# A change to a kernel

A Trainium2 kernel in Tile. Each change is traced through the code before it is run; then its result is given, and at the end why.

## The inputs

From the reference program:

~~~python
D_MODEL = 1024
BATCH = 1
SEQ = 2048
DEPTH = 1
HEAD_DIM = 64
A_HEADS = D_MODEL // 128
B_HEADS = D_MODEL // 256
C_HEADS = D_MODEL // 256
A_DIM = A_HEADS * HEAD_DIM
B_DIM = B_HEADS * HEAD_DIM
C_DIM = C_HEADS * HEAD_DIM
D_MIX = A_DIM + B_DIM + C_DIM
IN_SPLITS = (A_DIM, A_DIM, A_DIM, A_HEADS, 2 * B_DIM, B_DIM, B_HEADS, B_HEADS, B_DIM, C_DIM, C_DIM, C_DIM, C_DIM)
IN_WIDTH = 3 * A_DIM + A_HEADS + 4 * B_DIM + 2 * B_HEADS + 4 * C_DIM
Q_BLOCK = 128
MLSTM_CHUNK = 64
HGRN_CHUNK = 16
MLSTM_CONV = 4
FFN_CONV = 3
D_FF = ((8 * D_MODEL // 3 + 255) // 256) * 256
EPS = 1e-6
kernel_name = "hymba_fox_mlstm_hgrn2_trunk"
_drawn_inputs = setup_inputs
def setup_inputs(seed: int = 0) -> dict:
    key = jax.random.key(seed)
    ks = jax.random.split(key, 16)
    f32 = jnp.float32
    nrm = lambda k, shape, s: jax.random.normal(k, shape, f32) * s
    gate_offsets = jnp.concatenate([
        jnp.zeros((3 * A_DIM,), f32), jnp.linspace(1.0, 4.0, A_HEADS, dtype=f32),
        jnp.zeros((3 * B_DIM + B_HEADS,), f32), jnp.linspace(3.0, 6.0, B_HEADS, dtype=f32),
        jnp.zeros((B_DIM + 4 * C_DIM,), f32)])
    return {
        "x": nrm(ks[0], (BATCH, SEQ, D_MODEL), 1.0),
        "lb_logits": nrm(ks[1], (DEPTH, C_DIM), 0.5),
        "norm_mix_g": 1.0 + nrm(ks[2], (DEPTH, D_MODEL), 0.02),
        "w_in": nrm(ks[3], (DEPTH, D_MODEL, IN_WIDTH), D_MODEL ** -0.5),
        "b_in": nrm(ks[4], (DEPTH, IN_WIDTH), 0.02) + gate_offsets,
        "a_q_g": 1.0 + nrm(ks[5], (DEPTH, HEAD_DIM), 0.02),
        "a_k_g": 1.0 + nrm(ks[6], (DEPTH, HEAD_DIM), 0.02),
        "b_conv_w": nrm(ks[7], (DEPTH, MLSTM_CONV, 2 * B_DIM), MLSTM_CONV ** -0.5),
        "out_g": 1.0 + nrm(ks[8], (DEPTH, D_MIX), 0.02),
        "w_out": nrm(ks[9], (DEPTH, D_MIX, D_MODEL), D_MIX ** -0.5),
        "norm_ffn_g": 1.0 + nrm(ks[10], (DEPTH, D_MODEL), 0.02),
        "w_up": nrm(ks[11], (DEPTH, D_MODEL, 2 * D_FF), D_MODEL ** -0.5),
        "ffn_conv_w": nrm(ks[12], (DEPTH, FFN_CONV, 2 * D_FF), FFN_CONV ** -0.5),
        "ffn_conv_b": nrm(ks[13], (DEPTH, 2 * D_FF), 0.02),
        "w_down": nrm(ks[14], (DEPTH, D_FF, D_MODEL), D_FF ** -0.5),
    }
def setup_inputs(seed=0):
    import zlib
    import numpy as np
    out = dict(_drawn_inputs(seed))
    spreads = {}
    factors = {'a_q_g': 5.271, 'a_k_g': 5.204, 'out_g': 4.353, 'norm_ffn_g': 4.767, 'ffn_conv_b': 4.729}
    for name, (base, spread) in spreads.items():
        noise = np.random.default_rng([zlib.crc32(name.encode()), seed]).standard_normal(out[name].shape)
        drawn = base * np.exp(spread * noise) if base else spread * noise
        out[name] = __import__('jax').numpy.asarray(drawn.astype(out[name].dtype))
    for name, factor in factors.items():
        out[name] = (out[name] * factor).astype(out[name].dtype)
    return out
~~~

## The kernel

This version passes the check below. Parts that the changes do not touch are left out, as marked.

~~~python
from contextlib import ExitStack
import numpy as np
import concourse.bass as bass
import concourse.tile as tile
from concourse import mybir
from concourse._compat import with_exitstack
F32 = mybir.dt.float32
F32R = mybir.dt.float32r
BF16 = mybir.dt.bfloat16
U8 = mybir.dt.uint8
I32 = mybir.dt.int32
AF = mybir.ActivationFunctionType
ALU = mybir.AluOpType
AX = mybir.AxisListType
PSUM = bass.MemoryType.PSUM
DRAM = bass.MemoryType.DRAM
P = 128
T = 2048
D = 1024
DT = D // P
HD = 64
AH = 8
BH = 4
CH = 4
DFF = 2816
NP = DFF // P
BLK = 512
NBLK = T // BLK
# ... lines 29 to 37 stand in the diff
    "bo ci cg bv b0 b1 c0 c1 k0 k1 q0 q1 v0 v1",
    "bo ci cg bv b0 b1 c0 c1 v1 v0 k0 q0 k1 q1",
)
OFF_AQ, OFF_AK, OFF_AV, OFF_AF = 0, 512, 1024, 1536
OFF_BQK, OFF_BV, OFF_BI, OFF_BF, OFF_BO = 1544, 2056, 2312, 2316, 2320
OFF_CQ, OFF_CF, OFF_CI, OFF_CG = 2576, 2832, 3088, 3344
def shape_consts():
    i = np.arange(P)
    ident = np.eye(P, dtype=np.float32)
    mnat = np.where(i[None, :] > i[:, None], np.float32(NEG), np.float32(0)).astype(np.float32)
    mtr = np.where(i[None, :] < i[:, None], np.float32(NEG), np.float32(0)).astype(np.float32)
# ... lines 49 to 51 left out
    while h < P:
        m = (s // (2 * h) == t // (2 * h)) & ((s // h) % 2 == 0)
        masks.append(m[:, (i // h) % 2 == 1])
# ... lines 55 to 58 left out
    for h in range(BH):
        sel8[h::BH, h] = 1.0
        sel2[h, h // 2, (h % 2) * HD : (h % 2 + 1) * HD] = 1.0
    return {
        "ident": ident,
        "mnat": mnat,
        "mtr": mtr,
# ... lines 66 to 68 left out
    }
class K:
    def __init__(self, ctx, tc, a, out):
        self.ctx, self.tc, self.nc, self.a, self.out = ctx, tc, tc.nc, a, out
        self.n = 0
        self.ready = {}
    def nm(self, s):
        self.n += 1
        return f"{s}_{self.n}"
    def t(self, pool, shape, dt=F32, tag=None, bufs=None):
# ... lines 79 to 84 stand in the diff
    h = k.t(pool, shp, tag=tag + "h")
    u = k.t(pool, shp, tag=tag + "u")
    nc.vector.tensor_scalar(out=ms, in0=ss, scalar1=1.0 / n, scalar2=EPS * epsf, op0=ALU.mult, op1=ALU.add)
    nc.vector.tensor_scalar(out=h, in0=ss, scalar1=-0.5 / n, scalar2=-0.5 * EPS * epsf, op0=ALU.mult, op1=ALU.add)
    nc.vector.tensor_scalar(
# ... lines 90 to 101 stand in the diff
    xn = k.t(pool, [P, D], tag="xn")
    nc.scalar.activation(xn, x, AF.Square, accum_out=ss)
    rstd = k.t(pool, [P, 1], tag="nrs")
    rms_scale(k, pool, rstd, ss, D, 1.0, "n")
    nc.vector.scalar_tensor_tensor(xn, x, rstd, gb, op0=ALU.mult, op1=ALU.mult)
    to_T(k, psum, ptag, xn, hi, lo, tok)
def norms_to_T(k, pool, psum, ptag, xs, gb, hi, lo, tok):
    nc = k.nc
    n = len(xs)
    ss = k.t(pool, [P, 4], tag="nss")[:, 0:n]
    for i, x in enumerate(xs):
        t = tok + i * P
        nc.scalar.activation(
            lo[:, :, t : t + P], x.rearrange("p (a t) -> p a t", t=P), AF.Square, accum_out=ss[:, i : i + 1]
        )
    rstd = k.t(pool, [P, 4], tag="nrs")[:, 0:n]
    rms_scale(k, pool, rstd, ss, D, 1.0, f"n{n}")
    for i, x in enumerate(xs):
        nc.vector.scalar_tensor_tensor(x, x, rstd[:, i : i + 1], gb, op0=ALU.mult, op1=ALU.mult)
        to_T(k, psum, ptag, x, hi, lo, tok + i * P)
def to_T(k, psum, ptag, xn, hi, lo, tok):
    nc = k.nc
    for q in range(2):
        ps = k.t(psum, [P, 4, P], tag=ptag, bufs=2)
        for j in range(4):
            dt = 4 * q + j
            nc.tensor.transpose(ps[:, j, :], xn[:, dt * P : (dt + 1) * P], k.ident)
        h = hi[:, 4 * q : 4 * q + 4, tok : tok + P]
        nc.scalar.activation(h, ps, AF.Copy)
        nc.vector.tensor_tensor(lo[:, 4 * q : 4 * q + 4, tok : tok + P], ps, h.bitcast(F32), op=ALU.subtract)
def load_split(k, wp, src, tag="w", n=2):
    nc = k.nc
    width = src.shape[1]
    hi = k.t(wp, [P, DT, width], F32R, tag=tag + "hi")
    lo = k.t(wp, [P, DT, width], F32R, tag=tag + "lo")
    for q in range(0, DT, n):
        raw = k.t(wp, [P, n, width], tag=tag + "raw")
        nc.sync.dma_start(raw, src[q * P : (q + n) * P, :].rearrange("(dt p) c -> p dt c", p=P))
        h = hi[:, q : q + n, :]
        nc.scalar.activation(h, raw, AF.Copy)
        nc.gpsimd.tensor_tensor(lo[:, q : q + n, :], raw, h.bitcast(F32), op=ALU.subtract)
    return hi, lo
def mm3(nc, out, lhs, rhs, n, lsl, rsl):
    for i in range(n):
        for j, (a, b) in enumerate(((0, 0), (0, 1), (1, 0))):
            nc.tensor.matmul(out, lsl(lhs[a], i), rsl(rhs[b], i), start=(i == 0 and j == 0), stop=(i == n - 1 and j == 2))
def z_norm(k, hf, b, pz, psum, xbufs):
    hi = k.t(pz, [P, DT, BLK], F32R, tag="hhi")
    lo = k.t(pz, [P, DT, BLK], F32R, tag="hlo")
    n = 1 if hf == b == 0 else sum(bufs for _, _, bufs in xbufs)
    for t in range(0, 4, n):
        xs = []
        for tt in range(t, t + n):
            t0 = hf * HALF + b * BLK + tt * P
            xp, tag, bufs = xbufs[tt % len(xbufs)]
            x = k.t(xp, [P, D], tag=tag, bufs=bufs)
            k.nc.sync.dma_start(x, k.a["x"][0, t0 : t0 + P, :])
            if t0 == 0:
                k.nc.sync.dma_start(k.gmix, k.a["norm_mix_g"][0:1, :].broadcast_to([P, D]))
            xs.append(x)
        norms_to_T(k, pz, psum, "t", xs, k.gmix, hi, lo, t * P)
    return hi, lo
def z_groups(k, hf, pz, wp, psum, xbufs):
    nc = k.nc
    hts = [z_norm(k, hf, 0, pz, psum, xbufs[0])]
    yield
    w_in, b_in = k.a["w_in"][0], k.a["b_in"][0]
    def nat_mm(ps, w, b, tt):
        mm3(nc, ps, hts[b], w, DT, lambda x, i: x[:, i, tt * P : (tt + 1) * P], lambda x, i: x[:, i, :])
    def ct_group(off, dst, r0, c):
        w = load_split(k, wp, w_in[:, off : off + 256], n=4)
        for b in range(2):
            for ct in range(2):
                ps = k.t(psum, [P, BLK], tag="w")
                mm3(nc, ps, w, hts[b], DT, lambda x, i: x[:, i, ct * P : (ct + 1) * P], lambda x, i: x[:, i, :])
                st = k.t(pz, [P, BLK], tag="z", bufs=3)
                nc.scalar.activation(st, ps, AF.Identity, bias=k.col[:, c + ct : c + ct + 1])
                t0 = hf * HALF + b * BLK
                nc.scalar.dma_start(dst[r0 + ct * P : r0 + (ct + 1) * P, t0 : t0 + BLK], st)
                yield ct == 1
    def nat_group(off, kind, g):
# ... lines 183 to 187 left out
        for b in range(2):
# ... lines 189 to 191 left out
            for tp in range(2):
                t0 = hf * HALF + b * BLK + tp * 2 * P
# ... lines 194 to 220 left out
                elif kind[0] == "v":
                    z4 = z.rearrange("p tt (h d) -> p tt h d", d=HD)
                    for tt in range(2):
# ... lines 224 to 226 left out
                        nc.scalar.activation(v[:, :, 0:64], z4[:, tt], AF.Copy)
                        nc.gpsimd.tensor_tensor(
                            v[:, :, 65:129], z4[:, tt], v[:, :, 0:64].bitcast(F32), op=ALU.subtract
                        )
                        nc.sync.dma_start(
                            k.s_v[t0 + tt * P : t0 + (tt + 1) * P, 4 * g : 4 * g + 4, :], v.bitcast(F32)
                        )
                else:
                    if tp == 0:
                        zs, ss = [], k.t(pz, [P, 16], tag="ss")
                    zs.append((z, qk_squares(k, pz, z, ss[:, 8 * tp : 8 * tp + 8]), t0))
                    if tp == 1:
                        qk_norm_T(k, pz, psum, zs, ss, kind, g)
                if gated and tp == 1:
                    pr = k.t(psum, [36, BLK], tag="w")
                    for tt in range(4):
                        nc.tensor.transpose(pr[:, tt * P : (tt + 1) * P], pg[:, tt, :], k.ident)
                    (gates_a if kind == "va" else gates_b)(k, pz, pr, hf * 2 + b)
                yield tp == 1
    groups = {
# ... lines 247 to 252 left out
        "c0": ct_group(OFF_CQ, k.s_c, 0, 4),
# ... lines 254 to 256 left out
        "q0": nat_group(OFF_AQ, "q", 0),
# ... lines 258 to 261 left out
    order = ORDER[hf].split()
    order = order[:2] * 2 + [g for g in order[2:-2] for _ in range(2)] + order[-2:] * 2
    for n, i in enumerate(order):
        if n == 2:
            hts.append(z_norm(k, hf, 1, pz, psum, xbufs[1]))
        for end in groups[i]:
            if end:
                k.ready[i] = k.ready.get(i, 0) + 1
            yield
            if end:
                break
def qk_squares(k, pz, z, ss):
    nc = k.nc
    hi = k.t(pz, [P, 2, 2 * P], F32R, tag="h", bufs=3)
    sq = hi.bitcast(F32).rearrange("p c (a d) -> p (c a) d", d=HD)
    nc.scalar.activation(sq, z.rearrange("p tt (h d) -> p (tt h) d", d=HD), AF.Square)
    nc.vector.tensor_reduce(ss, sq, axis=AX.X, op=ALU.add)
    return hi
def qk_norm_T(k, pz, psum, zs, ss, kind, g):
    nc = k.nc
    rstd = k.t(pz, [P, 16], tag="rstd")
    rms_scale(k, pz, rstd, ss, HD, 1.0, "h")
    gcol = k.gq if kind == "q" else k.gk
    dhi, dlo = (k.s_qh, k.s_ql) if kind == "q" else (k.s_kh, k.s_kl)
    for n, (z, hi, t0) in enumerate(zs):
        z8 = z.rearrange("p tt (h d) -> p (tt h) d", d=HD)
        r8 = rstd[:, 8 * n : 8 * n + 8].unsqueeze(2).broadcast_to([P, 8, HD])
        nc.gpsimd.tensor_tensor(z8, z8, r8, op=ALU.mult)
        ps = k.t(psum, [P, 2, 2 * P], tag="t", bufs=2)
        for c in range(2):
            for tt in range(2):
                nc.tensor.transpose(
                    ps[:, c, tt * P : (tt + 1) * P],
                    z[:, tt, c * P : (c + 1) * P],
                    k.ident,
                )
        lo = k.t(pz, [P, 2, 2 * P], F32R, tag="l", bufs=2)
# ... lines 299 to 305 stand in the diff
    nc = k.nc
    n = z.shape[0]
    nc.vector.scalar_tensor_tensor(lf, z, -1.0, z, op0=ALU.mult, op1=ALU.max)
    nc.scalar.activation(lf, lf, AF.Tanh, scale=0.5)
    nc.scalar.activation(lf, lf, AF.Ln, scale=0.5, bias=k.half[0:n])
    nc.vector.scalar_tensor_tensor(lf, z, 0.0, lf, op0=ALU.min, op1=ALU.add)
def gates_a(k, pz, pr, blk):
    nc = k.nc
    A = slice(0, AH)
# ... lines 315 to 317 left out
    nc.scalar.activation(z[A], pr[A], AF.Copy)
# ... lines 319 to 322 left out
    nc.vector.scalar_tensor_tensor(fl[A], cs[A], -1.0, fc[A].bitcast(F32), op0=ALU.mult, op1=ALU.subtract)
    bs = slice(blk * BLK, (blk + 1) * BLK)
    nc.sync.dma_start(k.s_fc[:, 0, bs], fc[A].bitcast(F32))
    nc.sync.dma_start(k.s_fc[:, 1, bs], fl[A].bitcast(F32))
def gates_b(k, pz, pr, blk):
    nc = k.nc
    G, F = slice(0, 4), slice(32, 36)
# ... lines 330 to 334 left out
    nc.scalar.activation(z[0:36], pr[0:36], AF.Copy)
# ... lines 336 to 339 left out
    nc.vector.tensor_tensor(aa[G], z[G], bb[G], op=ALU.subtract)
# ... lines 341 to 353 left out
    rows = g(4)
    ah, al, mh, ml = rows.bitcast(F32R)[G], z.bitcast(F32R)[F], lf.bitcast(F32R)[F], bb.bitcast(F32R)[F]
    nc.vector.tensor_copy(ah, aa[G])
    nc.vector.tensor_tensor(al, aa[G], rows[G], op=ALU.subtract)
    w = lf
    nc.vector.tensor_tensor(ch4(w)[G], mp[G].unsqueeze(2).broadcast_to([4, 4, P]), mm4[G], op=ALU.subtract)
    nc.scalar.activation(rows[32:36], w[G], AF.Exp)
    nc.vector.tensor_tensor(aa4[G], aa4[G], mm4[G, :, P - 1 : P].broadcast_to([4, 4, P]), op=ALU.subtract)
    nc.scalar.activation(rows[64:68], aa[G], AF.Exp)
    nc.vector.tensor_tensor(bb[G], bb[G], mm[G], op=ALU.add)
    nc.scalar.activation(rows[96:100], bb[G], AF.Exp, scale=-1.0)
    nc.vector.tensor_copy(mm[F], mm[G])
    nc.vector.tensor_copy(mh, mm[F])
    nc.vector.tensor_tensor(ml, mm[F], lf[F], op=ALU.subtract)
    for i, x in enumerate((rows[G], z[F], lf[F], bb[F], rows[32:36], rows[64:68], rows[96:100])):
        nc.sync.dma_start(k.s_rows[blk, 4 * i : 4 * i + 4], x)
def phase_b(k, blk, pb, psum):
    nc = k.nc
    t0 = blk * BLK
    qk = k.t(pb, [P, 4, BLK], tag="b_qk")
    for ct in range(4):
# ... lines 375 to 385 left out
        nc.scalar.activation(th, y, AF.Tanh, scale=0.5)
# ... lines 387 to 396 left out
    rows = k.t(pb, [72, BLK], F32R, tag="rows")
# ... lines 398 to 401 left out
    pt = k.t(psum, [P, 4, 12], tag="b")
# ... lines 403 to 433 left out
        nc.tensor.matmul(pe, k.identb, k.mtr.unsqueeze(1).broadcast_to([P, 4, P]), start=False, stop=True)
# ... lines 435 to 439 left out
        ps = [k.t(psum, [P, 2, P], tag="b") for _ in range(2)]
# ... lines 441 to 493 left out
    sq = qk[:, 2:4, :].rearrange("p a (n d) -> p (a n) d", d=HD)
    nc.sync.dma_start(gate, k.s_n[t0 : t0 + BLK, 256:512].rearrange("(tt p) c -> p tt c", p=P))
    nc.scalar.activation(gate, gate, AF.Tanh, scale=0.5)
# ... lines 497 to 499 left out
    num = nd16[:, :, 0:64]
    finish_heads(k, pb, num, r, gate, 1.0, t0, 512, sq, sq)
def finish_heads(k, pb, num, r, gate, epsf, t0, col, sq, out):
    nc = k.nc
    nc.scalar.activation(sq, num, AF.Square)
    ss = k.t(pb, [P, 16], tag="f_ss")
    nc.vector.tensor_reduce(ss, sq, axis=AX.X, op=ALU.add)
    if r is not None:
        nc.vector.tensor_tensor(ss, ss, r, op=ALU.mult)
        nc.vector.tensor_tensor(ss, ss, r, op=ALU.mult)
# ... lines 510 to 513 left out
    nc.vector.tensor_tensor(out, num, s.unsqueeze(2).broadcast_to([P, 16, HD]), op=ALU.mult)
# ... lines 515 to 519 left out
def phase_c(k, blk, pb, psum):
    nc = k.nc
    t0 = blk * BLK
# ... lines 523 to 525 left out
    for j in range(2):
# ... lines 527 to 530 left out
        nc.scalar.activation(th, th, AF.Tanh, scale=0.5)
# ... lines 532 to 540 left out
        nc.scalar.activation(qt, zq, AF.Tanh, scale=0.5)
        q = k.q2
        att = k.t(pb, [P, 4, 2, P], tag="att")
# ... lines 544 to 565 left out
        yield
        for (r, i), eng in zip(heads, engs):
            eng.tensor_tensor(q[r, :, i, :], q[r, :, i, :], chunks(tot[r]), op=ALU.mult)
        h, lv = 1, 0
        while h < P:
# ... lines 571 to 573 left out
            rk = slice(0, P - h if h >= 32 else P)
            ps = k.t(psum, [P, 8, HD], tag="b")
# ... lines 576 to 583 left out
            nc.vector.copy_predicated(
                second(att[rk].rearrange("p c i t -> p (c i) t")),
                k.cmask[rk, lv, :].rearrange("p (n h) -> p n h", h=h).unsqueeze(1).broadcast_to([rk.stop, 8, nb, h]),
                ps[rk].rearrange("p m (n h) -> p m n h", h=h),
            )
            yield
            t4 = tot.rearrange("p (c n two) -> p c n two", c=4, two=2)
            k4 = kk.rearrange("p (c n two h) -> p c n two h", c=4, two=2, h=h)[:, :, :, 0, :]
            for (r, i), eng in zip(heads, engs):
                q4 = second(q[r, :, i, :])
                eng.tensor_tensor(q4, q4, t4[r, :, :, 0:1].broadcast_to([HD, 4, nb, h]), op=ALU.mult)
            engs[2].tensor_tensor(k4, k4, t4[:, :, :, 1:2].broadcast_to([P, 4, nb, h]), op=ALU.mult)
# ... lines 596 to 601 left out
        for c in range(4):
            yield
            cs = slice(c * P, (c + 1) * P)
            po = k.t(psum, [P, 2, HD], tag="b")
            for i in range(2):
                vh = v[:, c, (2 * j + i) * HD : (2 * j + i + 1) * HD]
                nc.tensor.matmul(po[:, i, :], att[:, c, i, :], vh, start=True, stop=False)
                nc.tensor.matmul(po[:, i, :], q[:, c, i, :], k.cstate[:, j, :], start=False, stop=True)
            nc.scalar.activation(oc[:, c, j], po, AF.Copy)
            pk = k.t(psum, [P, P], tag="b")
            nc.tensor.transpose(pk, kk[:, cs], k.ident)
            kn = k.t(pb, [P, P], tag="c_kn")
            nc.scalar.activation(kn, pk, AF.Copy)
            pu = k.t(psum, [P, P], tag="b")
            nc.tensor.matmul(pu, kn, v[:, c, j * P : (j + 1) * P], start=True, stop=True)
            for i in range(2):
                r = slice(i * HD, (i + 1) * HD)
                nc.vector.scalar_tensor_tensor(
# ... lines 620 to 622 left out
                    pu[r, i * HD : (i + 1) * HD],
                    op0=ALU.mult,
                    op1=ALU.add,
                )
    gate = k.t(pb, [P, 4, 256], tag="p4", bufs=2)
    for c in range(0, 4, 2):
        gz = k.t(pb, [P, 2, 256], tag="ld", bufs=2)
        gc = gate[:, c : c + 2, :]
        nc.sync.dma_start(gz, k.s_n[t0 + c * P : t0 + (c + 2) * P, 768:1024].rearrange("(tt p) c -> p tt c", p=P))
        nc.scalar.activation(gc, gz, AF.Tanh, scale=0.5)
        nc.vector.scalar_tensor_tensor(gc, gc, 1.0, gz, op0=ALU.add, op1=ALU.mult)
    nc.gpsimd.tensor_tensor(gate, gate, k.gbc[:, 256:512].unsqueeze(1).broadcast_to([P, 4, 256]), op=ALU.mult)
# ... lines 635 to 648 stand in the diff
    ld(KB[64:68], k.s_one[6:10])
    ld(KB[68:70], k.s_fc[h])
    ld(QA[0:64], k.s_qh[r])
    ld(QA[64:128], k.s_ql[r])
# ... lines 653 to 689 stand in the diff
    d = max(j - 4 * qb, 0)
# ... lines 691 to 787 stand in the diff
    order = [8 * hf + 4 * s + c for hf in range(2) for c in range(4) for s in range(2)]
    x2s = {}
    def load(i):
        y = k.t(py, [P, D], tag="yin", bufs=1)
        nc.sync.dma_start(y, k.s_y[i * P : (i + 1) * P, :])
        yh = k.t(py, [P, DT, P], F32R, tag="yh")
        yl = k.t(py, [P, DT, P], F32R, tag="yl")
        for q in range(2):
            ps = k.t(pst[q], [P, 4, P], tag="ty", bufs=1)
            for j in range(4):
                ct = 4 * q + j
                nc.tensor.transpose(ps[:, j, :], y[:, ct * P : (ct + 1) * P], k.ident)
            qs = slice(4 * q, 4 * q + 4)
            nc.scalar.activation(yh[:, qs, :], ps, AF.Copy)
            nc.vector.tensor_tensor(yl[:, qs, :], ps, yh[:, qs, :].bitcast(F32), op=ALU.subtract)
        return yh, yl
    def norm(i):
        hf, s, c = i // 8, i // 4 % 2, slice(i % 4 * P, (i % 4 + 1) * P)
        x = x2s.pop(i)
        ss = k.t(po, [P, 1], tag="nss")
        xn = k.t(po, [P, D], tag="xn", bufs=1)
        nc.scalar.activation(xn, x, AF.Square, accum_out=ss)
        rstd = k.t(po, [P, 1], tag="nrs")
        rms_scale(k, po, rstd, ss, D, 1.0, "n")
        nc.vector.scalar_tensor_tensor(xn, x, rstd, k.gffn, op0=ALU.mult, op1=ALU.mult)
        for q in range(2):
            ps = k.t(psn, [P, 4, P], tag="tn", bufs=2)
            for j in range(4):
                dt = 4 * q + j
                nc.tensor.transpose(ps[:, j, :], xn[:, dt * P : (dt + 1) * P], k.ident)
            pc = k.t(po, [P, 4, P], tag="pc", bufs=2)
            nc.scalar.activation(pc, ps, AF.Copy)
            nc.sync.dma_start(k.s_h[hf, q, s, :, :, c], pc)
        nc.sync.dma_start(k.s_x2[i * P : (i + 1) * P, :], x)
    y = load(order[0])
    for n, i in enumerate(order):
        x2 = x2s[i] = k.t(po, [P, D], tag="x2", bufs=2)
        nc.sync.dma_start(x2, a["x"][0, i * P : (i + 1) * P, :])
        ynext = load(order[n + 1]) if n + 1 < len(order) else None
        for m in range(2):
            ps = k.t(psw[n % 2], [P, BLK], tag="w", bufs=2)
            ns = slice(m * BLK, (m + 1) * BLK)
# ... lines 830 to 837 left out
def h_tiles(k, fx, names):
    for n in names.split():
        k.hp[n] = tuple(fx.tile([P, 4, BLK], F32R, tag=n + x, name=n + x) for x in "hl")
def h_split(k, n, dt, x, eng):
    h, lo = k.hp[n]
    k.nc.scalar.activation(h[:, dt, :], x, AF.Copy)
    eng.tensor_tensor(lo[:, dt, :], x, h[:, dt, :].bitcast(F32), op=ALU.subtract)
def h_unit(k, hf, part, dt):
# ... lines 846 to 848 left out
    def raw(q, s):
# ... lines 850 to 852 left out
    def sub(x, y):
        t = tmp()
        nc.vector.tensor_tensor(t, x, y, op=ALU.subtract)
        return t
    r12, r22 = raw(0, 1), raw(1, 1)
# ... lines 858 to 875 left out
def up_first(k):
    nc = k.nc
    raws = {}
    for n, q, ct in (("a11", 0, 0), ("a12", 1, 0), ("a22", 1, NP)):
        t = raws[n] = k.t(k.hpool, [P, 4, P], tag="w")
        src = k.a["w_up"][0][q * BLK : (q + 1) * BLK, ct * P : (ct + 1) * P]
# ... lines 882 to 890 left out
def up_blocks(k, fw, p, names):
    nc = k.nc
    def raw(q, ct):
        t = k.t(fw, [P, 4, P], tag="w")
        src = k.a["w_up"][0][q * BLK : (q + 1) * BLK, ct * P : (ct + 1) * P]
# ... lines 896 to 919 left out
    def product(ps, w, n, start=True):
# ... lines 921 to 935 left out
        nc.scalar.activation(u, ps, AF.Identity, scale=cw(2), bias=cw(3))
# ... lines 937 to 945 left out
    held = None
# ... lines 947 to 1012 left out
def ffn_down(k, hf, fw):
    nc = k.nc
    first = {}
# ... lines 1016 to 1019 left out
    def load_g(n, j):
        h, lo = (k.t(fw, [P, BLK], F32R, tag="w") for _ in range(2))
        raw = lo.bitcast(F32)
        nc.sync.dma_start(raw, k.s_g[hf, n, j])
        return raw, h, lo
    def load_w(n, j):
        h, lo = (k.t(fw, [P, BLK], F32R, tag="w") for _ in range(2))
        if n < 4:
            raw = lo.bitcast(F32)
            nc.sync.dma_start(raw, k.s_w[n, j])
        else:
            raw = k.t(fw, [P, BLK], tag="w")
# ... lines 1032 to 1037 left out
    steps = [(n, j) for n in range(7) for j in range(nj)]
    raws, ready = {}, {}
    def loads(i):
        n, j = steps[i]
        raws[i] = load_g(prods[n][0], j), load_w(prods[n][1], j)
# ... lines 1043 to 1068 left out
    def tt(o, x, y, op=ALU.add):
        nc.vector.tensor_tensor(o, x, y, op=op)
    st = {}
# ... lines 1072 to 1088 left out
    def store(n, i):
        if n in where:
            nc.sync.dma_start(quarter(out_at, *where[n])[:, i, :], st["x1" if n == 1 else "x"][i])
    side = {}
# ... lines 1093 to 1095 left out
        side[65] = lambda: up_first(k)
    later = {}
    tail = 3 if hf == 1 else 1
    with k.tc.manual_schedule():
# ... lines 1100 to 1103 left out
        tiles = {}
        for i, (n, j) in enumerate(steps):
# ... lines 1106 to 1115 left out
            if i in later:
                first = later.pop(i)() or first
# ... lines 1118 to 1139 left out
def tile_trunk(tc, a, out):
    with ExitStack() as ctx:
        _trunk(ctx, tc, a, out)
def merge(main, side, rate):
    due = 0.0
    for _ in main:
        due += rate()
        while due >= 1.0:
            due -= 1.0
            if next(side, False) is False:
                due = 0.0
                break
def _trunk(ctx, tc, a, out):
    nc = tc.nc
    k = K(ctx, tc, a, out)
    def pool(stack, name, bufs, **kw):
        if kw.get("space") is not DRAM:
            kw["reuse_waits"] = "tile"
        return stack.enter_context(tc.tile_pool(name=name, bufs=bufs, **kw))
    dp = pool(ctx, "scratch", 1, space=DRAM)
    for name, shape in (
# ... lines 1161 to 1164 left out
        ("s_v", [T, AH, 130]),
        ("s_fc", [AH, 2, T]),
# ... lines 1167 to 1175 left out
        ("s_y", [T, 1024]),
# ... lines 1177 to 1179 left out
    k.ident = cp.tile([P, P], F32, tag="ident", name="ident")
    nc.scalar.dma_start(k.ident, a["ident"])
# ... lines 1182 to 1184 left out
    pool(ctx, "pad", 1, side="right").tile([P, 8], F32, tag="padr", name="padr")
    with ExitStack() as ms:
        cm = pool(ms, "cmix", 1)
        def mconst(name, shape, dt=F32, src=None):
            t = cm.tile(list(shape), dt, tag=name, name=name)
            if src is not None:
                nc.sync.dma_start(t, src)
            return t
        bc = ExitStack()
        pb = pool(bc, "bc", 1, side="right")
        psb = pool(bc, "psb", 3, space=PSUM, side="right")
        k.q2 = pb.tile([P, 4, 2, P], F32, tag="q2", name="q2")
        nc.gpsimd.memset(k.q2, 0.0)
        with ExitStack() as zs:
            pz = pool(zs, "z", 2)
            wp = pool(zs, "w", 2)
            psw = pool(zs, "psw", 3, space=PSUM)
            k.gmix = pz.tile([P, D], F32, tag="gmix", name="gmix", bufs=1)
            xb, xw = ((pb, "v", 2), (pb, "p4", 2)), ((wp, "wraw", 2),)
            z = z_groups(k, 0, pz, wp, psw, (xb, xb))
            next(z)
            pz.tile([P, 24], F32, tag="padz", name="padz", bufs=1)
            state(k, mconst)
            for _ in range(ZC):
                next(z)
            consts(k, a, cp, mconst, pz, psw, cm)
# ... lines 1211 to 1233 stand in the diff
    fx = pool(ctx, "ffnx", 1)
    fx.tile([P, 64], F32, tag="padf", name="padf")
    k.hp = {}
    h_tiles(k, fx, "b11 b21 t1 t2 t4")
    k.hpool = pool(ctx, "hpool", 10)
    with ExitStack() as os_:
        po = pool(os_, "po", 2)
        k.gffn = po.tile([P, D], F32, tag="gffn", name="gffn", bufs=1)
        nc.sync.dma_start(k.gffn, a["norm_ffn_g"][0:1, :].broadcast_to([P, D]))
        pst = pool(os_, "pst", 2, space=PSUM)
        pso = pool(os_, "pso", 2, space=PSUM)
        psz = pool(os_, "psz", 1, space=PSUM)
        phase_out(k, w, py, (psy, psz), po, (psy, pso), pst)
    wo.close()
    fw = pool(ctx, "fw", 23, side="right")
    fx2 = pool(ctx, "ffnx2", 1, side="right")
    h_tiles(k, fx2, "t3 b22")
    psp = [pool(ctx, f"psp{i}", 1, space=PSUM) for i in range(4)]
    k.psp = [psp[i] for i in (2, 3, 1, 0)]
    first = up_first(k)()
    h_parts(k, 0, 1)
    for hf in range(2):
        ffn_up(k, hf, fw, first)
        first = ffn_down(k, hf, fw)
def mixers(k, pb, psum):
    for b in range(NBLK):
        while min(k.ready.get(g, 0) for g in ("bv", "bo", "b0", "b1", "ci", "cg", "c0", "c1")) <= b:
            yield False
        mb, mc = phase_b(k, b, pb, psum), phase_c(k, b, pb, psum)
        for _ in range(6):
            next(mb)
            yield True
        live = [mb, mc]
        while live:
            g = live.pop(0)
            if next(g, g) is not g:
                live.append(g)
            yield True
def state(k, mconst):
# ... lines 1273 to 1279 left out
    k.carry = mconst("carry", [AH, 3])
    nc.vector.memset(k.carry, 0.0)
    nc.vector.memset(k.carry[:, 2:3], NEG)
    k.bstate = mconst("bstate", [P, 2, 2, 65])
    nc.vector.memset(k.bstate, 0.0)
    k.cstate = mconst("cstate", [P, 2, HD])
    nc.vector.memset(k.cstate, 0.0)
def consts(k, a, cp, mconst, pz, psum, cm):
    nc = k.nc
    def cast(dst, src):
        raw = cm.tile([P, P], F32, tag="craw", name=k.nm("craw"))[:, 0 : src.shape[1]]
        nc.sync.dma_start(raw, src)
        nc.vector.tensor_copy(dst, raw)
    k.identb = mconst("identb", [P, P], BF16)
    k.mnat = mconst("mnat", [P, P], BF16)
    k.mtr = mconst("mtr", [P, P], BF16)
    k.allneg = mconst("allneg", [P, P], BF16)
    k.cmask = mconst("cmask", [P, 7, HD], U8)
    nc.vector.tensor_copy(k.identb, k.ident)
    cast(k.mnat, a["mnat"])
    cast(k.mtr, a["mtr"])
    nc.vector.memset(k.allneg, NEG)
    for i in range(7):
        cast(k.cmask[:, i, :], a["cmask"][:, i * HD : (i + 1) * HD])
# ... lines 1304 to 1330 left out
    ps = k.t(psum, [P, 28], tag="t", bufs=2)
# ... lines 1332 to 1336 left out
    for i, src in enumerate((a["ffn_conv_w"][0, 0], a["ffn_conv_w"][0, 1], a["ffn_conv_w"][0, 2], a["ffn_conv_b"][0])):
        fr = k.t(pz, [2 * NP, P], tag="pg")
        nc.sync.dma_start(fr, src.rearrange("(c p) -> c p", p=P))
        ps = k.t(psum, [P, 2 * NP], tag="t", bufs=2)
# ... lines 1341 to 1354 left out
_INS = [
# ... lines 1356 to 1358 left out
def kernel(**inputs):
# ... lines 1360 to 1362 left out
    src = {n: np.ascontiguousarray(inputs[n]) for n in _INS}
# ... lines 1364 to 1373 left out
~~~

## The check

Each version is built for the chip and then run in the instruction-level simulator with its race detector on. The run must end, and the outputs must be finite and agree with the reference within bounds. A version can fail by a data race, a semaphore race, a deadlock, NaN or inf, wrong values, a read of memory that it has not written, or a refusal by the build. The simulator fills memory that was never written with NaN and refuses most reads of bytes that still belong to an earlier tile. Tile gives a tile its slot at its first write; tiles of one tag take their slots in the order in which the code first writes them, while other ready work may be reordered; a deadlock over slots is found when the kernel is built.

## Change 1, to the kernel above

~~~diff
--- before.py
+++ after.py
@@ -29,9 +29,10 @@
 HALF = 1024
 EPS = 1e-6
 NEG = -1e30
-SKEW, LEAD0, LEAD = 2, 8, 22
-PLM = 3
-RZ0, RZ1, RA = 2.2, (2.2, 4.7), 2
+SKEW, LEAD0, LEAD = 3, 8, 22
+PLM = 4
+RZ0, RZ1 = 2.4, (2.4, 7.0)
+WO, WOS = 48, 24
 ZC = 6
 AHEAD = 4
 ORDER = (
@@ -79,6 +80,9 @@
         kw = {} if bufs is None else {"bufs": bufs}
         return pool.tile(list(shape), dt, tag=tag, name=self.nm(tag), **kw)
 def rms_scale(k, pool, out, ss, n, epsf, tag):
+    for _ in rms_steps(k, pool, out, ss, n, epsf, tag):
+        pass
+def rms_steps(k, pool, out, ss, n, epsf, tag):
     nc = k.nc
     shp = list(ss.shape)
     ms = k.t(pool, shp, tag=tag + "m")
@@ -90,12 +94,14 @@
         out=out.bitcast(I32), in0=ms.bitcast(I32), scalar1=-0.5, scalar2=float(0x5F3759DF), op0=ALU.mult, op1=ALU.add
     )
     for _ in range(3):
+        yield
         if shp[1] == 1:
             nc.vector.scalar_tensor_tensor(u, out, h, out, op0=ALU.mult, op1=ALU.mult)
         else:
             nc.vector.tensor_tensor(u, out, out, op=ALU.mult)
             nc.vector.tensor_tensor(u, u, h, op=ALU.mult)
         nc.vector.scalar_tensor_tensor(out, u, 1.5, out, op0=ALU.add, op1=ALU.mult)
+    yield
 def norm_to_T(k, pool, psum, ptag, x, gb, hi, lo, tok):
     nc = k.nc
     ss = k.t(pool, [P, 1], tag="nss")
@@ -299,7 +305,7 @@
         nc.scalar.activation(hi, ps, AF.Copy, scale=gcol)
         nc.vector.scalar_tensor_tensor(lo, ps, gcol, hi.bitcast(F32), op0=ALU.mult, op1=ALU.subtract)
         for dst, src in ((dhi, hi), (dlo, lo)):
-            nc.sync.dma_start(
+            nc.scalar.dma_start(
                 dst[g * 256 : (g + 1) * 256, t0 : t0 + 2 * P].rearrange("(c p) t -> p c t", p=P), src.bitcast(F32)
             )
 def log_sigmoid(k, lf, z):
@@ -635,14 +641,26 @@
     num = oc.rearrange("p c j i d -> p (c j i) d")
     sq = att.rearrange("p c i (n d) -> p (c i n) d", d=HD)
     finish_heads(k, pb, num, None, gate, 4.0, t0, 768, sq, num)
-def att_prep(k, h, pa, psum, st):
-    nc = k.nc
+class Later:
+    def __init__(self):
+        self.t, self.todo = 0, {}
+    def put(self, steps, f):
+        self.todo.setdefault(self.t + steps, []).append(f)
+    def step(self):
+        for f in self.todo.pop(self.t, ()):
+            f()
+        self.t += 1
+    def drain(self):
+        while self.todo:
+            self.step()
+def att_load(k, h, st):
     r = slice(h * HD, (h + 1) * HD)
     QA, KA, QB, KB = (k.t(k.pat[f"{t[1]}{h % 2}"], [P, T], F32R, tag=t) for t in ("QA", "KA", "QB", "KB"))
     V = k.t(k.pat[f"V{h % 2}"], [P, 16, 130], F32R, tag="V")
-    st.update(QA=QA, KA=KA, QB=QB, KB=KB, V=V, h=h, o=None)
+    o = k.t(k.pat[f"o{h % 2}"], [P, 16, 65], tag="ao")
+    st.update(QA=QA, KA=KA, QB=QB, KB=KB, V=V, h=h, o=o)
     def ld(dst, src):
-        nc.sync.dma_start(dst.bitcast(F32), src)
+        k.nc.sync.dma_start(dst.bitcast(F32), src)
     ld(QB[0:64], k.s_qh[r])
     ld(KB[0:64], k.s_kh[r])
     ld(QB[64:70], k.s_one[0:6])
@@ -653,37 +671,45 @@
     ld(KA[0:64], k.s_kl[r])
     ld(KA[64:128], k.s_kh[r])
     ld(V, k.s_v[:, h, :].rearrange("(jt p) c -> p jt c", p=P))
-    for qb in range(4):
-        mx = k.t(pa, [P, 4, 4], tag="mx")
-        if qb < 3:
-            nc.vector.memset(mx, NEG)
-        for i in range(4):
-            q0 = qb * BLK + i * P
-            for kb in range(qb + 1):
-                last = kb == qb
-                n = P * (i + 1) if last else BLK
-                nn = max(n, 256)
-                ps = k.t(psum, [P, BLK], tag="m", bufs=2)
-                nc.tensor.matmul(
-                    ps[:, 0:nn], QB[0:70, q0 : q0 + P], KB[0:70, kb * BLK : kb * BLK + nn], start=True, stop=not last
+def att_maxima(k, sts, pa, ps, later):
+    nc = k.nc
+    for st in sts:
+        for qb in range(4):
+            QB, KB = st["QB"], st["KB"]
+            mx = k.t(pa, [P, 4, 4], tag="mx")
+            if qb < 3:
+                nc.vector.memset(mx, NEG)
+            for i in range(4):
+                q0 = qb * BLK + i * P
+                for kb in range(qb + 1):
+                    last = kb == qb
+                    n = P * (i + 1) if last else BLK
+                    nn = max(n, 256)
+                    m = k.t(ps["m"], [P, BLK], tag="m")
+                    nc.tensor.matmul(
+                        m[:, 0:nn], QB[0:70, q0 : q0 + P], KB[0:70, kb * BLK : kb * BLK + nn], start=True, stop=not last
+                    )
+                    if last:
+                        nc.tensor.matmul(m[:, n - P : n], k.identb, k.mnat, start=False, stop=True)
+                    nc.vector.tensor_reduce(mx[:, i, kb : kb + 1], m[:, 0:n], axis=AX.X, op=ALU.max)
+                    if i < 3 or not last:
+                        yield
+            def rows(mx=mx, QB=QB, qb=qb):
+                m4 = k.t(pa, [P, 4], tag="m4")
+                nc.vector.tensor_reduce(m4, mx, axis=AX.X, op=ALU.max)
+                later.put(1, lambda: put(m4))
+            def put(m4, QB=QB, qb=qb):
+                pm = k.t(ps["x"], [4, P], tag="x")
+                nc.tensor.transpose(pm, m4, k.ident)
+                nc.vector.tensor_tensor(
+                    QB[64:68, qb * BLK : (qb + 1) * BLK].rearrange("p (i q) -> p i q", q=P),
+                    pm.unsqueeze(1).broadcast_to([4, 4, P]),
+                    k.ident[0:4, 0:4].unsqueeze(2).broadcast_to([4, 4, P]),
+                    op=ALU.mult,
                 )
-                if last:
-                    nc.tensor.matmul(ps[:, n - P : n], k.identb, k.mnat, start=False, stop=True)
-                nc.vector.tensor_reduce(mx[:, i, kb : kb + 1], ps[:, 0:n], axis=AX.X, op=ALU.max)
-                if i < 3 or not last:
-                    yield
-        m4 = k.t(pa, [P, 4], tag="m4")
-        nc.vector.tensor_reduce(m4, mx, axis=AX.X, op=ALU.max)
-        pm = k.t(psum, [4, P], tag="m", bufs=2)
-        nc.tensor.transpose(pm, m4, k.ident)
-        nc.vector.tensor_tensor(
-            QB[64:68, qb * BLK : (qb + 1) * BLK].rearrange("p (i q) -> p i q", q=P),
-            pm.unsqueeze(1).broadcast_to([4, 4, P]),
-            k.ident[0:4, 0:4].unsqueeze(2).broadcast_to([4, 4, P]),
-            op=ALU.mult,
-        )
-        yield
-def att_scores(k, st, pa, psum, qb, j):
+            rows()
+            yield
+def att_scores(k, st, pa, ps, qb, j):
     nc = k.nc
     QA, KA, QB, KB = (st[x] for x in ("QA", "KA", "QB", "KB"))
     js = slice(j * P, (j + 1) * P)
@@ -691,97 +717,157 @@
     c0 = min(d * P, 256)
     q0 = d * P
     qs = slice(qb * BLK + c0, (qb + 1) * BLK)
-    ps = k.t(psum, [P, BLK], tag="s", bufs=2)
-    nc.tensor.matmul(ps[:, c0:], KB[0:70, js], QB[0:70, qs], start=True, stop=False)
-    nc.tensor.matmul(ps[:, c0:], KA[:, js], QA[:, qs], start=False, stop=j < 4 * qb)
+    s = k.t(ps["s"], [P, BLK], tag="s")
+    nc.tensor.matmul(s[:, c0:], KB[0:70, js], QB[0:70, qs], start=True, stop=False)
+    nc.tensor.matmul(s[:, c0:], KA[:, js], QA[:, qs], start=False, stop=j < 4 * qb)
     if j >= 4 * qb:
-        nc.tensor.matmul(ps[:, q0 : q0 + P], k.identb, k.mtr, start=False, stop=d < 3)
+        nc.tensor.matmul(s[:, q0 : q0 + P], k.identb, k.mtr, start=False, stop=d < 3)
         if d == 3:
-            nc.tensor.matmul(ps[:, c0:q0], k.identb, k.allneg, start=False, stop=True)
-    pf = k.t(pa, [P, BLK], tag="pf", bufs=3)
-    nc.scalar.activation(pf[:, c0:], ps[:, c0:], AF.Exp)
-    ph = k.t(pa, [P, BLK], F32R, tag="ph", bufs=3)
+            nc.tensor.matmul(s[:, c0:q0], k.identb, k.allneg, start=False, stop=True)
+    pf = k.t(pa, [P, BLK], tag="pf", bufs=4)
+    nc.scalar.activation(pf[:, c0:], s[:, c0:], AF.Exp)
+    ph = k.t(pa, [P, BLK], F32R, tag="ph", bufs=4)
     nc.scalar.activation(ph[:, c0:], pf[:, c0:], AF.Copy)
-    pl = k.t(pa, [P, BLK], F32R, tag="pl", bufs=3)
-    eng = nc.vector if j % PLM == PLM - 1 else nc.gpsimd
-    eng.tensor_tensor(pl[:, c0:], pf[:, c0:], ph[:, c0:].bitcast(F32), op=ALU.subtract)
-    return c0, ph, pl
-def att_values(k, st, pa, psum, qb, j, c0, ph, pl):
-    nc = k.nc
-    V = st["V"]
+    pl = k.t(pa, [P, BLK], F32R, tag="pl", bufs=4)
+    def low(eng):
+        eng.tensor_tensor(pl[:, c0:], pf[:, c0:], ph[:, c0:].bitcast(F32), op=ALU.subtract)
+    return low, (c0, ph, pl)
+def att_values(k, st, pa, ps, later, qb, j, c0, ph, pl):
+    nc = k.nc
+    V, h, o = st["V"], st["h"], st["o"]
     if j == 0:
-        st["po"] = k.t(psum, [65, BLK], tag="pv", bufs=1)
-        if st["o"] is None:
-            st["o"] = k.t(k.pat[f"o{st['h'] % 2}"], [P, 16, 65], tag="ao")
-    po, o = st["po"], st["o"]
+        st["po"] = k.t(ps["pv"], [65, BLK], tag="pv")
+    po = st["po"]
     nj = 4 * qb + 4
     nc.tensor.matmul(po[:, c0:], V[:, j, 0:65], ph[:, c0:], start=j == 0, stop=False)
     nc.tensor.matmul(po[0:64, c0:], V[:, j, 65:129], ph[:, c0:], start=False, stop=False)
     nc.tensor.matmul(po[:, c0:], V[:, j, 0:65], pl[:, c0:], start=False, stop=j == nj - 1)
     if j < nj - 1:
         return
-    oT = k.t(k.pat["oT"], [65, BLK], tag="oT")
-    nc.scalar.activation(oT, po, AF.Copy)
-    pt = k.t(psum, [P, 4, 65], tag="m", bufs=2)
-    for tt in range(4):
-        nc.tensor.transpose(pt[:, tt, :], oT[:, tt * P : (tt + 1) * P], k.ident[0:65, 0:65])
-    nc.vector.tensor_copy(o[:, 4 * qb : 4 * qb + 4, :], pt)
-    if st["h"] == AH - 1:
-        att_finish(k, st["h"], pa, o, 4 * qb, 4)
+    def out():
+        oT = k.t(k.pat["oT"], [65, BLK], tag="oT")
+        nc.scalar.activation(oT, po, AF.Copy)
+        later.put(1, lambda: turn(oT))
+    def turn(oT):
+        pt = k.t(ps["x"], [P, 4, 65], tag="x")
+        for tt in range(4):
+            nc.tensor.transpose(pt[:, tt, :], oT[:, tt * P : (tt + 1) * P], k.ident[0:65, 0:65])
+        nc.vector.tensor_copy(o[:, 4 * qb : 4 * qb + 4, :], pt)
+    later.put(1, out)
+    if h == AH - 1:
+        att_finish(k, h, pa, o, 4 * qb, 4, later, 4)
     elif qb == 3:
-        att_finish(k, st["h"], pa, o, 0, 16)
-def att_finish(k, h, pa, o, t0, n):
+        att_finish(k, h, pa, o, 0, 16, later, 4)
+def att_finish(k, h, pa, o, t0, n, later, wait):
     nc = k.nc
     o = o[:, t0 : t0 + n, :]
     r = slice(h * HD, (h + 1) * HD)
     num = o[:, :, 0:64]
-    rl = k.t(pa, [P, n], tag="rl")
-    nc.vector.reciprocal(rl, o[:, :, 64])
-    sq = k.t(pa, [P, n, HD], tag="asq", bufs=1)
-    nc.scalar.activation(sq, num, AF.Square)
-    ss = k.t(pa, [P, n], tag="ass")
-    nc.vector.tensor_reduce(ss, sq, axis=AX.X, op=ALU.add)
-    nc.vector.tensor_tensor(ss, ss, rl, op=ALU.mult)
-    nc.vector.tensor_tensor(ss, ss, rl, op=ALU.mult)
-    s = k.t(pa, [P, n], tag="as")
-    rms_scale(k, pa, s, ss, HD, 1.0, "a")
-    nc.vector.tensor_tensor(s, s, rl, op=ALU.mult)
-    nc.vector.tensor_tensor(sq, num, s.unsqueeze(2).broadcast_to([P, n, HD]), op=ALU.mult)
-    nc.gpsimd.tensor_tensor(sq, sq, k.ga[:, r].unsqueeze(1).broadcast_to([P, n, HD]), op=ALU.mult)
-    nc.gpsimd.dma_start(k.s_y[t0 * P : (t0 + n) * P, r].rearrange("(tt p) d -> p tt d", p=P), sq)
-def attention(k, pa, psum):
+    w = {}
+    pieces = [slice(i, i + 4) for i in range(0, n, 4)]
+    def first():
+        w["rl"] = k.t(pa, [P, n], tag="rl")
+        w["sq"] = k.t(pa, [P, n, HD], tag="asq", bufs=1)
+        w["ss"] = k.t(pa, [P, n], tag="ass")
+        nc.vector.reciprocal(w["rl"], o[:, :, 64])
+    def square(c):
+        nc.scalar.activation(w["sq"][:, c], num[:, c], AF.Square)
+    def total(c):
+        nc.vector.tensor_reduce(w["ss"][:, c], w["sq"][:, c], axis=AX.X, op=ALU.add)
+    def scale():
+        nc.vector.tensor_tensor(w["ss"], w["ss"], w["rl"], op=ALU.mult)
+        nc.vector.tensor_tensor(w["ss"], w["ss"], w["rl"], op=ALU.mult)
+        w["s"] = k.t(pa, [P, n], tag="as")
+        w["chain"] = rms_steps(k, pa, w["s"], w["ss"], HD, 1.0, "a")
+    def link():
+        next(w["chain"], None)
+    def times(c):
+        if c.start == 0:
+            nc.vector.tensor_tensor(w["s"], w["s"], w["rl"], op=ALU.mult)
+        nc.vector.tensor_tensor(
+            w["sq"][:, c], num[:, c], w["s"][:, c].unsqueeze(2).broadcast_to([P, 4, HD]), op=ALU.mult
+        )
+    def gain(c):
+        nc.gpsimd.tensor_tensor(
+            w["sq"][:, c], w["sq"][:, c], k.ga[:, r].unsqueeze(1).broadcast_to([P, 4, HD]), op=ALU.mult
+        )
+    def store():
+        nc.sync.dma_start(k.s_y[t0 * P : (t0 + n) * P, r].rearrange("(tt p) d -> p tt d", p=P), w["sq"])
+    i = wait
+    later.put(i, first)
+    for c in pieces:
+        later.put(i, lambda c=c: square(c))
+        later.put(i + 1, lambda c=c: total(c))
+        i += 1
+    i += 1
+    later.put(i, scale)
+    for _ in range(4):
+        later.put(i, link)
+        i += 1
+    for c in pieces:
+        later.put(i, lambda c=c: times(c))
+        later.put(i + 1, lambda c=c: gain(c))
+        i += 1
+    later.put(i + 2, store)
+def attention(k, pa, ps, side):
     sts = [{} for _ in range(AH)]
-    def preps():
-        for h in range(AH):
-            yield from att_prep(k, h, pa, psum, sts[h])
-    prep = preps()
-    for _ in range(LEAD0):
-        next(prep)
-        yield
-    lead, pend = LEAD0, []
-    for h, st in enumerate(sts):
-        for qb in range(4):
-            for j in range(4 * qb + 4):
-                pend.append((st, pa, psum, qb, j, *att_scores(k, st, pa, psum, qb, j)))
-                if len(pend) > SKEW:
-                    att_values(k, *pend.pop(0))
-                for _ in range(2 if lead < LEAD else 1):
-                    next(prep, None)
-                    lead += 1
-                lead -= 1
-                yield
-    for x in pend:
-        att_values(k, *x)
-    yield
-def w_out_load(k, pw, pr):
+    later = Later()
+    with k.tc.manual_schedule():
+        att_load(k, 0, sts[0])
+        att_load(k, 1, sts[1])
+        mx = att_maxima(k, sts, pa, ps, later)
+        for _ in range(LEAD0):
+            next(mx)
+            later.step()
+        lead, pend, low, t = LEAD0, [], None, 0
+        for h, st in enumerate(sts):
+            for qb in range(4):
+                for j in range(4 * qb + 4):
+                    prev, (low, x) = low, att_scores(k, st, pa, ps, qb, j)
+                    pend.append((st, pa, ps, later, qb, j, *x))
+                    for f in side.get(t, ()):
+                        f()
+                    if prev is not None:
+                        prev(k.nc.vector)
+                    if t % PLM < PLM - 1:
+                        low(k.nc.gpsimd)
+                        low = None
+                    for _ in range(2 if lead < LEAD else 1):
+                        next(mx, None)
+                        lead += 1
+                    lead -= 1
+                    if len(pend) > SKEW:
+                        att_values(k, *pend.pop(0))
+                        if h and qb == 0 and j == SKEW - 1 and h + 1 < AH:
+                            att_load(k, h + 1, sts[h + 1])
+                    later.step()
+                    t += 1
+        if low is not None:
+            low(k.nc.vector)
+        for x in pend:
+            att_values(k, *x)
+            later.step()
+        later.drain()
+def w_out_load(k, pw, pr, side, t, every):
     nc = k.nc
     whi = [k.t(pw, [P, D], F32R, tag=f"wohi{ct}") for ct in range(DT)]
     wlo = [k.t(pw, [P, D], F32R, tag=f"wolo{ct}") for ct in range(DT)]
+    raws = {}
+    def load(ct):
+        raws[ct] = k.t(pr, [P, D], tag="woraw")
+        nc.sync.dma_start(raws[ct], k.a["w_out"][0, ct * P : (ct + 1) * P, :])
+    def split(ct, c):
+        nc.scalar.activation(whi[ct][:, c], raws[ct][:, c], AF.Copy)
+    def low(ct, c):
+        nc.gpsimd.tensor_tensor(wlo[ct][:, c], raws[ct][:, c], whi[ct][:, c].bitcast(F32), op=ALU.subtract)
     for ct in range(DT):
-        raw = k.t(pr, [P, D], tag="woraw")
-        nc.sync.dma_start(raw, k.a["w_out"][0, ct * P : (ct + 1) * P, :])
-        nc.scalar.activation(whi[ct], raw, AF.Copy)
-        nc.gpsimd.tensor_tensor(wlo[ct], raw, whi[ct].bitcast(F32), op=ALU.subtract)
+        side.setdefault(t, []).append(lambda ct=ct: load(ct))
+        for i in range(2):
+            c = slice(i * BLK, (i + 1) * BLK)
+            n = t + every // 2 + 4 * i
+            side.setdefault(n, []).append(lambda ct=ct, c=c: split(ct, c))
+            side.setdefault(n + 1, []).append(lambda ct=ct, c=c: low(ct, c))
+        t += every
     return whi, wlo
 def phase_out(k, w, py, pst, po, psw, psn):
     nc, a = k.nc, k.a
@@ -1211,23 +1297,23 @@
             mix = mixers(k, pb, psb)
             merge(z, mix, lambda: RZ0)
             merge(z_groups(k, 1, pz, wp, psw, (xw, xw)), mix, lambda: RZ1[k.ready["c1"] >= 3])
+            for _ in mix:
+                pass
+        bc.close()
+        wo = ExitStack()
+        wor = ExitStack()
         with ExitStack() as at:
             k.pat = {n: pool(at, "at_" + n, 1) for n in ("ga", "oT", "B0", "B1", "A0", "A1", "V1", "o1")}
             pa = pool(at, "att", 2)
             k.pat.update((n, pool(at, "at_" + n, 1)) for n in ("o0", "V0"))
-            psa = pool(at, "psa", 2, space=PSUM)
+            psa = {n: pool(at, "ps" + n, b, space=PSUM) for n, b in (("m", 3), ("s", 2), ("x", 1), ("pv", 2))}
             k.ga = k.pat["ga"].tile([P, 512], F32, tag="ga", name="ga", bufs=1)
             nc.sync.dma_start(k.ga, a["out_g"][0:1, 0:512].broadcast_to([P, 512]))
-            att = attention(k, pa, psa)
-            for _ in mix:
-                for _ in range(RA):
-                    next(att, None)
-            bc.close()
-            wo = ExitStack()
-            wor = ExitStack()
-            w = w_out_load(k, pool(wo, "wo", 1, side="right"), pool(wor, "wor", 1, side="right"))
-            for _ in att:
-                pass
+            side = {}
+            w = w_out_load(
+                k, pool(wo, "wo", 1, side="right"), pool(wor, "wor", 1, side="right"), side, WO, WOS
+            )
+            attention(k, pa, psa, side)
     wor.close()
     py = pool(wo, "y", 2, side="right")
     psy = pool(wo, "psy", 1, space=PSUM, side="right")
~~~

### Trace

**Step 1. The hunks in order.**
- Constants: `SKEW` 2→3, `PLM` 3→4, new rates `RZ0`, `RZ1`; `RA` goes, `WO, WOS = 48, 24` arrive.
- `rms_scale` drains a new generator `rms_steps`, whose yields fall before each of three iterations and at the end.
- `qk_norm_T`: the q/k stores move from `nc.sync` to `nc.scalar`.
- `att_prep` splits into `att_load` (DMAs, tag `ao` tile) and `att_maxima`; a `Later` class queues closures by step.
- `att_scores`, `att_values`: PSUM pools `s`, `x`, `pv`; `pf`, `ph`, `pl` get 4 buffers; the subtraction is deferred.
- `att_finish` is cut into closures over up to 20 steps; tag `asq` stays at `bufs=1`.
- `attention` runs in `k.tc.manual_schedule()`; `w_out_load` fills `side`.
- `_trunk`: `mix` is drained inside `zs`, `bc` closes earlier, and four PSUM pools replace `psa`.

**Step 2. Constants and rms_steps.** `RA` has no remaining printed reader. The four `link` calls do setup and iteration start, then iterations 1, 2, 3: the first `next` stops at the first yield after the seed, the second, third and fourth finish one iteration each. So the scale is complete before `times`. Arithmetic is unaltered.

**Step 3. Stores on the scalar queue.** SP and ACT both issue HWDGE DMAs. Order with the later loads of `k.s_qh` comes from Tile's tracked dependencies, not from a shared queue. No cast is involved, since `src.bitcast(F32)` is stored.

**Step 4. Draining mix.** `for _ in mix: pass` ends only if `min(k.ready...)` reaches 4. Each listed group yields two ends per half, and `merge` exhausts both `z_groups`, so the count is 4. `bc.close()` then follows the last use of `pb` and `psb`.

**Step 5. PSUM and SBUF space.** Banks are 3 + 2 + 1 + 2 = 8, with `psw` and `psb` closed. The `x` tile `[P,4,65]` needs 1040 bytes, under one bank. SBUF: four Q/K pools 64 KiB, V 16.25, `ao` 8.1, p tiles 24, `asq` 4, `ga` and `oT` 4, about 1 for small tiles, weights 64 and raw 4, together about 189 KiB. The constant pools are partly unprinted, so the exact total cannot be formed; what is printed leaves well over 5 KiB of the 208.

**Step 6. Late binding of `put`.** `lambda: put(m4)` looks up `put` in `att_maxima`'s scope. Could the next `def put` replace it first? A definition occurs at the end of each `qb`; the shortest gap is `qb=0` of a new head, 4 `next` calls. With two calls per step, at most 3 occur between `rows()` and the step that runs `put`. The defaults are still the right ones.

**Step 7. Maxima before scores.** The count is 4(qb+1) yields per block, 40 per head. After main step t, calls made are 8+2(t+1) for t<14 and t+23 afterwards. Head 0: block 1 ends at call 12 (t=1), `put` at t=2, its scores from t=4; block 3 ends at call 40 (t=17), `put` at t=18, scores from t=24. Head h+1 is entered at call 40(h+1)+1, t=40h+18; `att_load(h+1)` runs at t=40h+2, so `st["QB"]` exists.

**Step 8. Loads over the old head.** A score at step s is popped at s+3. At head h, j=2, the pop is head h−1's j=15, and then `att_load` writes head h−1's Q, K and V slots. Every matmul on those tiles is already written. The new `ao` tile takes its slot only at its first `turn`, long after the old reads.

**Step 9. `pv`, `x`, `oT`.** `out` comes one step after the last value while the next block's `po` takes the second `pv` buffer. `oT` is written at +1 and read at +2, with at least 4 steps between blocks. Each `x` tile is written and read in one closure. These hold.

**Step 10. The `asq` slot between head 6 and head 7.** Does one buffer suffice when finishes overlap? Head 6's last score is at t=6·40+39=279, popped at 282, where `att_finish(k, h, pa, o, 0, 16, later, 4)` is called with four pieces. Relative to 282: squares 4–7, totals 5–8, scale at 9, links 9–12, `times` 13–16, `gain` 14–17, store at 19. In steps: squares 286–289, `times` 295–298, store 301.

Head 7 takes the other branch, `if h == AH - 1:`, and finishes each block. Block 0's last score is t=283, popped at 286, so `first` and `square` run at 290 and `total` at 291. This `square` is the first write of a new `asq` tile.

With `w["sq"] = k.t(pa, [P, n, HD], tag="asq", bufs=1)`, that write needs the slot of head 6's tile, whose accessors include `times`, `gain` and the store, written at 295–301.

**Step 11. Does per-engine order rescue it?** If the engines only keep their own written order, the cycle is:
- VectorE: head 7's `total` (291) stands before head 6's `times` (295–298).
- `total` reads what head 7's `square` writes.
- `square` on ScalarE needs the slot, released only after head 6's store.
- The store needs `gain`, which needs `times`, behind `total`.

VectorE is strict FIFO in the Trainium skill's tensor-engine page, so nothing on the chip passes `total`. ScalarE is stuck too, with later `Exp` work behind `square`. A global written order fails sooner, at `square`. Only a scheduler moving `times` ahead of `total` would escape, and the code sits in `manual_schedule()`.

**Step 12. Other finishes.** Heads 0–6 are 40 steps apart and finish in 19, so no overlap there. Head 7 block 0 stores at 299 while block 1's `square` is at 298: again an inversion, though across queues without a VectorE cycle. Blocks 1 and 2 (store 307, square 310) do not overlap.

**Step 13. Side work.** `woraw` has one buffer: load at t, splits at t+12 and t+16, lows at t+13 and t+17, next load at t+24. The last is at 48+7·24+17=233, below 320. Sound.

**Step 14. Weighing.** The only fault found is Step 10's slot cycle, which follows from fixed step numbers rather than timing. The build's slot assignment should meet it before any simulation. The residual doubt is how far the scheduler may reorder inside `manual_schedule()`. The forecast is a deadlock over the `asq` slot.

Verdict before the run: it deadlocks (chance of passing: 9 in 100).

### Result

The version deadlocked.

~~~text
DeadlockException: Deadlock detected!
Tile asq_3174_15350 (needed by I-15353, InstActivation from kernel.py::774) is waiting for a slot of tag 'asq' of pool 'att' (bufs=1); all of that tag's slots are held by asq_3148_15265.
Tile s_3194_15408 (needed by I-15409, InstMatmult from kernel.py::721) is waiting for a slot of tag 's' of pool 'pss' (bufs=2); all of that tag's slots are held by s_3176_15354, s_3185_15380.
If the tiles on a line above must be live at the same time, raise bufs= for their tag or give some of them another tag.
  line 1456, in kernel: with tile.TileContext(nc, schedule_with_timeline_sim=True) as tc:
~~~

## Trying a fix

Steps 10 and 11 found this fault: `asq_3174_15350` is the block tile that head 7's `square` must write, and `asq_3148_15265` is head 6's, still awaiting `times`. The `s` line is secondary: `Exp` sits behind `square`. Head 7 needs its own slots, two because of Step 12's overlap.

~~~diff
--- before.py
+++ after.py
@@ -768,5 +768,5 @@
     def first():
         w["rl"] = k.t(pa, [P, n], tag="rl")
-        w["sq"] = k.t(pa, [P, n, HD], tag="asq", bufs=1)
+        w["sq"] = k.t(pa, [P, n, HD], tag=f"asq{n}", bufs=1 if n == 16 else 2)
         w["ss"] = k.t(pa, [P, n], tag="ass")
         nc.vector.reciprocal(w["rl"], o[:, :, 64])
~~~

Head 7's `square` at 290 now takes a free slot of `asq4`, so `total` no longer holds back head 6's `times`. Block 1 at 298 takes the second slot, and block 2 at 310 follows block 0's store at 299. The two-buffer `rl`, `ass` and `as` tags also fit: their third tiles begin after an older one's last read. The cost is 2 KiB per partition beside about 189 KiB. Unprinted constants and a later hidden fault are the risks. Chance of passing: 83 in 100.

The patched version passed the check.

The pass confirms that giving head 7 its own `asq4` tiles removes the cycle, with `bufs=1` kept for head 6; the patched version was not run on a chip. The patch cures the fault and adds no order. It gives up 2 KiB per partition and no part of the change. No run tested whether one `asq4` slot, or two slots of the one shared tag, would have been enough.

## Why change 1 failed

The rule that decides the case comes from the check's text and the message: a tile takes its slot at its first write, and a later tile of the tag waits until a slot is free, so the accesses that must end to free that slot may not wait for that write, whether through data or through one engine's order.

The earlier kernel also had `bufs=1`, but its `att_finish` wrote everything through the store before returning, so no two finishes could interleave.

On a chip. The build stops while the instructions are being ordered, so no program exists and nothing reaches a chip.

The trace in hindsight. The trace's forecast was right. Step 10 decided it by placing head 7's first `square` before head 6's store; Step 11 closed the cycle through `total`.

The result settles Step 14's doubt about reordering: nothing moved `times` ahead of `total`. The message fits per-engine order rather than one global order, because score matmuls after the blocked `square` still got `s` slots.

Step 12's second inversion (square 298, store 299) stands in the patched version's written order too, but block 1 takes the second `asq4` slot and does not wait for that store. Step 5 rested on unprinted constants; the patched version fits with 2 KiB more.

To carry over. When a straight-line tail is cut into closures run at later steps, tabulate for each tag the first write of each user and the last access of every earlier user. Include the user that takes a different branch (here the last head), and, where `bufs` or more earlier users still have accesses written after that first write, follow the waits through data and through each engine's order to see whether they close a cycle.
